# A change to a kernel

A Trainium2 kernel in Tile. Each change is traced through the code before it is run; then its result is given, and at the end why.

## The inputs

From the reference program:

~~~python
D_MODEL = 1024
BATCH = 1
SEQ = 512
DEPTH = 2
CTX_LEN = 256
GRID_W = 64
EXPAND = 2
D_INNER = EXPAND * D_MODEL
HG_KEY_DIM = 128
HG_HEADS = D_INNER // HG_KEY_DIM
HG_VAL_DIM = D_INNER // HG_HEADS
HG_CHUNK = 64
RG_BLOCK = 256
RG_HEADS = D_INNER // RG_BLOCK
RG_CONV_W = 4
RG_C = 8.0
N_HG = (DEPTH + 1) // 2
N_RG = DEPTH // 2
EPS = 1e-6
kernel_name = 'hybrid_hgrn2_rglru_prefix_dit'
F32 = jnp.float32
_drawn_inputs = setup_inputs
def setup_inputs(seed: int = 0) -> dict:
    key = jax.random.key(seed)
    ks = jax.random.split(key, 24)
    n = jax.random.normal
    D, E = D_MODEL, D_INNER
    u = jax.random.uniform(ks[21], (N_RG, 2, E), minval=0.9, maxval=0.999)
    s = u ** (1.0 / RG_C)
    return {
        'x': n(ks[0], (BATCH, SEQ, D), F32),
        'c': n(ks[1], (BATCH, D), F32),
        'ctx': n(ks[2], (BATCH, CTX_LEN, D), F32),
        'c_ctx': n(ks[3], (D,), F32),
        'ada_w': n(ks[4], (DEPTH, D, 3 * D), F32) * (0.5 * D ** -0.5),
        'ada_b': n(ks[5], (DEPTH, 3 * D), F32) * 0.02,
        'norm_g': 1.0 + 0.02 * n(ks[6], (DEPTH, D), F32),
        'final_norm_g': 1.0 + 0.02 * n(ks[7], (D,), F32),
        'hg_w_in': n(ks[8], (N_HG, D, 5 * E), F32) * D ** -0.5,
        'hg_lower_bounds': n(ks[9], (DEPTH + 1, E), F32) * 0.5,
        'hg_norm_g': 1.0 + 0.02 * n(ks[10], (N_HG, E), F32),
        'hg_w_out': n(ks[11], (N_HG, E, D), F32) * E ** -0.5,
        'rg_w_in': n(ks[12], (N_RG, D, 2 * E), F32) * D ** -0.5,
        'rg_conv_w': n(ks[13], (N_RG, RG_CONV_W, E), F32) * RG_CONV_W ** -0.5,
        'rg_conv_b': n(ks[14], (N_RG, E), F32) * 0.02,
        'rg_w_a': n(ks[15], (N_RG, 2, RG_HEADS, RG_BLOCK, RG_BLOCK), F32) * RG_BLOCK ** -0.5,
        'rg_b_a': n(ks[16], (N_RG, 2, E), F32) * 0.02,
        'rg_w_x': n(ks[17], (N_RG, 2, RG_HEADS, RG_BLOCK, RG_BLOCK), F32) * RG_BLOCK ** -0.5,
        'rg_b_x': n(ks[18], (N_RG, 2, E), F32) * 0.02,
        'rg_lambda': jnp.log(s) - jnp.log1p(-s),
        'rg_w_out': n(ks[19], (N_RG, E, D), F32) * E ** -0.5,
    }
def setup_inputs(seed=0):
    import zlib
    import numpy as np
    out = dict(_drawn_inputs(seed))
    spreads = {}
    factors = {'norm_g': 4.749,
     'final_norm_g': 8.62,
     'hg_lower_bounds': 8.0,
     'hg_norm_g': 8.0,
     'rg_b_a': 41.837,
     'rg_b_x': 30.854,
     'rg_conv_b': 3.24}
    for name, (base, spread) in spreads.items():
        noise = np.random.default_rng([zlib.crc32(name.encode()), seed]).standard_normal(out[name].shape)
        drawn = base * np.exp(spread * noise) if base else spread * noise
        out[name] = __import__('jax').numpy.asarray(drawn.astype(out[name].dtype))
    for name, factor in factors.items():
        out[name] = (out[name] * factor).astype(out[name].dtype)
    return out
~~~

## The kernel

This version passes the check below.

~~~python
from contextlib import ExitStack
import concourse.bass as bass
import concourse.tile as tile
from concourse import mybir
F32 = mybir.dt.float32
F32R = mybir.dt.float32r
U8 = mybir.dt.uint8
AF = mybir.ActivationFunctionType
ALU = mybir.AluOpType
PSUM = bass.MemoryType.PSUM
P = 128
CTX = 256
LAT = 512
NT = CTX + LAT
HN = NT // 2
ROWS, GW = 8, 64
DK = 8
NH = 16
NC = NT // P
NLEV = 7
NM = 5
RH = 8
EPS = 1e-6
_COLS = {}
_n = 0
for _name, _w in (("c", 16), ("ada_b0", 24), ("ada_b1", 24), ("norm_g", 16), ("final_g", 8), ("hg_lb", 48),
                  ("hg_g", 16), ("conv_w", 64), ("conv_b", 16), ("b_a", 32), ("b_x", 32), ("lam", 32)):
    _COLS[_name] = (_n, _w)
    _n += _w
NPRM = _n
NCST = 3 * P + 2 + 32 * NM
def view(t, off, dims):
    a = t[:]
    if isinstance(a, Nothing):
        return a
    return bass.AP(tensor=a.tensor, offset=a.offset + off, ap=[a.ap[0]] + [list(d) for d in dims])
def perm(ap):
    return ap.rearrange("p (w r) -> p r w", r=ROWS)
def grid(ap):
    return ap.rearrange("p (r w) -> p r w", w=GW)
class Nothing:
    def __call__(self, *a, **k):
        return self
    __getattr__ = __getitem__ = __call__
    def __iter__(self):
        return iter((self, self))
    def __enter__(self):
        return self
    def __exit__(self, *a):
        return False
class Weights:
    def __init__(self, nc, raw, hi, lo, aps, plan, ahead):
        self.nc, self.rp, self.hp, self.lp = nc, raw, hi, lo
        self.aps, self.plan, self.ahead = aps, plan, ahead
        self.taken, self.presplit = [], True
        self.nraw = self.nsplit = 0
        self.slots = {}
        self.raws, self.parts = {}, {}
    def load(self, upto):
        while self.nraw < min(upto, len(self.plan)):
            i = self.nraw
            kind, *key = self.plan[i]
            pl, tag, cols = self.slots.get(self.plan[i], (self.rp, "raw", 1024))
            t = pl.tile([P, cols], F32, name=f"raw{i}", tag=tag)[:, :1024]
            src = self.aps[kind]
            for j in key:
                src = src[j]
            self.nc.sync.dma_start(t, src)
            self.raws[i] = t
            self.nraw += 1
    def split(self, upto):
        while self.nsplit < min(upto, len(self.plan)):
            i = self.nsplit
            self.nsplit += 1
            if self.plan[i][0] == "ada":
                continue
            self.load(i + 1)
            hi = self.hp.tile([P, 1024], F32R, name=f"hi{i}", tag="hi")
            lo = self.lp.tile([P, 1024], F32R, name=f"lo{i}", tag="lo")
            r = self.raws.pop(i)
            self.nc.scalar.activation(hi, r, AF.Copy)
            self.nc.vector.tensor_tensor(lo, r, hi.bitcast(F32), ALU.subtract)
            self.parts[i] = (hi, lo)
    def get(self, *key):
        i = len(self.taken)
        self.taken.append(key)
        if self.plan is None:
            return Nothing()
        assert self.plan[i] == key, (self.plan[i], key)
        self.load(i + 1)
        self.split(i + 1)
        self.load(i + self.ahead)
        if self.presplit and i + 1 < len(self.plan) and self.plan[i + 1][0] != "ada":
            self.split(i + 2)
        return (self.raws if key[0] == "ada" else self.parts).pop(i)
def run_all(gen):
    for _ in gen or ():
        pass
def interleave(main, nsteps, filler, total):
    done, n = 0.0, 0
    for _ in main:
        n += 1
        while filler is not None and done < total * min(1.0, n / nsteps):
            try:
                done += next(filler)
            except StopIteration:
                filler = None
    run_all(filler)
def build(tc, ins, out, plan):
    nc = tc.nc
    PE, V, A, G = nc.tensor, nc.vector, nc.scalar, nc.gpsimd
    es = ExitStack()
    pool = lambda name, bufs=1, **k: es.enter_context(tc.tile_pool(name=name, bufs=bufs, **k))
    one = pool("one")
    dps = pool("dps", 4, space=PSUM)
    aps = pool("aps", 4, space=PSUM)
    rawp, hip, lop, blkp = pool("rawp", 2), pool("hip", 3), pool("lop", 3), pool("blkp")
    def dtile(name):
        return dps.tile([P, 512], F32, name=name, tag="d")
    def atile(name):
        return aps.tile([P, 512], F32, name=name, tag="a")
    names = {"ada": "ada", "in": "hgw", "v": "hgv", "out": "hgo", "rin": "rgi", "gate": "rgg", "rout": "rgo"}
    W = Weights(nc, rawp, hip, lop, {k: ins[n] for k, n in names.items()}, plan, 7)
    wget = W.get
    prm = one.tile([P, NPRM], F32, name="prm")
    nc.scalar.dma_start(prm, ins["prm"])
    cst = one.tile([P, NCST], F32, name="cst")
    nc.scalar.dma_start(cst, ins["cst"])
    masks = one.tile([P, NM, 32], U8, name="masks")
    ident, ones_d, ones_v = cst[:, 0:P], cst[:, P:2 * P], cst[:, 2 * P:3 * P]
    sel = cst[:, 3 * P:3 * P + 2]
    x1 = one.tile([P, DK, NT], F32, name="x1")
    for k in range(DK):
        nc.sync.dma_start(x1[:, k], ins["x"][:, k])
    V.tensor_copy(masks, cst[:, 3 * P + 2:].rearrange("p (l t) -> p l t", l=NM))
    def prm_(name, i=0, w=None):
        o, n = _COLS[name]
        return prm[:, o + i:o + i + (n if w is None else w)]
    epst = one.tile([P, 1], F32, name="epst")
    V.memset(epst, EPS)
    h_hi = one.tile([P, DK, NT], F32R, name="h_hi")
    h_lo = one.tile([P, DK, NT], F32R, name="h_lo")
    ada = [one.tile([P, 3, DK, 2], F32, name=f"ada{l}") for l in range(2)]
    amul = one.tile([P, DK, 2], F32, name="amul")
    sc = one.tile([P, DK, 32], F32, name="sc")
    V.memset(sc, 0.0)
    csig = one.tile([P, 16], F32, name="csig")
    A.activation(csig, prm_("c"), AF.Sigmoid)
    V.tensor_tensor(sc[:, :, 0:2], prm_("c").rearrange("p (k n) -> p k n", n=2),
                    csig.rearrange("p (k n) -> p k n", n=2), ALU.mult)
    lbt = one.tile([P, 6, 16], F32, name="lbt")
    lbs, oml = lbt[:, 4], lbt[:, 5]
    l3 = prm_("hg_lb").rearrange("p (r h) -> p r h", r=3)
    V.tensor_tensor(lbt[:, 3], l3[:, 0], l3[:, 1], ALU.max)
    V.tensor_tensor(lbt[:, 3], lbt[:, 3], l3[:, 2], ALU.max)
    for r in range(3):
        V.tensor_tensor(lbt[:, r], l3[:, r], lbt[:, 3], ALU.subtract)
    A.activation(lbt[:, 0:3], lbt[:, 0:3], AF.Exp)
    V.tensor_tensor(lbt[:, 3], lbt[:, 0], lbt[:, 1], ALU.add)
    V.tensor_tensor(lbt[:, 3], lbt[:, 3], lbt[:, 2], ALU.add)
    V.reciprocal(lbt[:, 3], lbt[:, 3])
    V.tensor_tensor(lbs, lbt[:, 0], lbt[:, 3], ALU.mult)
    V.tensor_scalar(oml, lbs, -1.0, 1.0, ALU.mult, ALU.add)
    spt = one.tile([P, 6, 32], F32, name="spt")
    sp4, sp8 = spt[:, 4], spt[:, 5]
    lam = prm_("lam")
    A.activation(spt[:, 0], lam, AF.Abs)
    A.activation(spt[:, 0], spt[:, 0], AF.Exp, scale=-1.0)
    V.tensor_scalar(spt[:, 1], spt[:, 0], 2.0, None, ALU.add)
    V.reciprocal(spt[:, 1], spt[:, 1])
    V.tensor_tensor(spt[:, 0], spt[:, 0], spt[:, 1], ALU.mult)
    V.tensor_tensor(spt[:, 1], spt[:, 0], spt[:, 0], ALU.mult)
    V.tensor_scalar(spt[:, 2], spt[:, 1], 2.0 / 17, 2.0 / 15, ALU.mult, ALU.add)
    for n in (13, 11, 9, 7, 5, 3, 1):
        V.tensor_tensor(spt[:, 2], spt[:, 2], spt[:, 1], ALU.mult)
        V.tensor_scalar(spt[:, 2], spt[:, 2], 2.0 / n, None, ALU.add)
    V.tensor_tensor(spt[:, 2], spt[:, 2], spt[:, 0], ALU.mult)
    V.tensor_scalar(spt[:, 3], lam, -1.0, 0.0, ALU.mult, ALU.max)
    V.tensor_tensor(spt[:, 2], spt[:, 2], spt[:, 3], ALU.add)
    V.tensor_scalar(sp4, spt[:, 2], 4.0, None, ALU.mult)
    V.tensor_scalar(sp8, spt[:, 2], -8.0, None, ALU.mult)
    def ada_block(l, b):
        ps = atile(f"ada{l}_{b}")
        for j in range(4):
            w = wget("ada", l, b, j)
            for k in range(2):
                PE.matmul(ps[32 * j:32 * j + 32, :], lhsT=sc[:, 2 * j + k, :], rhs=w[:, 512 * k:512 * k + 512],
                          start=k == 0, stop=k == 1, tile_position=(0, 32 * j))
            if j < 3:
                yield
        blk = blkp.tile([P, 512], F32, name=f"blk{l}_{b}", tag="blk")
        A.activation(blk, ps, AF.Copy)
        yield
        pt = atile(f"adat{l}_{b}")
        for m in range(4):
            PE.matmul(pt[:, 2 * m:2 * m + 2], lhsT=blk[:, P * m:P * m + P], rhs=sel,
                      start=m == 0, stop=m == 3, skip_group_check=True)
        b_ = prm_(f"ada_b{l}").rearrange("p (s d) -> p s d", s=3)
        for m in range(2):
            s, d = (m, 2 * b) if b < 4 else (2, 4 * (b - 4) + 2 * m)
            V.tensor_tensor(ada[l][:, s, d:d + 2, :], pt[:, 4 * m:4 * m + 4].rearrange("p (d n) -> p d n", n=2),
                            b_[:, s, d:d + 2][:, :, None].to_broadcast([P, 2, 2]), ALU.add)
        if b < 4:
            d = slice(2 * b, 2 * b + 2)
            V.scalar_tensor_tensor(amul[:, d], ada[l][:, 1, d], 1.0,
                                   prm_("norm_g", 8 * l + 2 * b, 2)[:, :, None].to_broadcast([P, 2, 2]),
                                   ALU.add, ALU.mult)
        yield
    def rstd_of(accs, cols, tag):
        n = cols // P
        pc = atile(f"ms{tag}")
        for c in range(n):
            for i, a in enumerate(accs):
                PE.matmul(pc[:, c:c + 1], lhsT=a[:, P * c:P * c + P], rhs=ones_d[:, 0:1], start=c == 0 and i == 0,
                          stop=c == n - 1 and i == len(accs) - 1, skip_group_check=True)
        r = one.tile([P, 8], F32, name=f"r{tag}", tag=f"r{tag}")
        A.activation(r[:, :n], pc[:, :n], AF.Sqrt, bias=epst, scale=1.0)
        V.reciprocal(r[:, :n], r[:, :n])
        outs = []
        for c0 in range(0, n, 3 if n == 6 else 4):
            m = 3 if n == 6 else 4
            pb = atile(f"rb{tag}_{c0}")
            for i in range(m):
                PE.matmul(pb[:, P * i:P * i + P], lhsT=r[:, c0 + i:c0 + i + 1].to_broadcast([P, P]), rhs=ident,
                          start=i == 0, stop=i == m - 1, skip_group_check=True)
            outs.append(pb[:, :P * m])
        return outs
    def sumsq(accs, tile_, k, c0, c1):
        e = k % len(accs)
        acc = accs[e][:, :c1 - c0]
        if k < len(accs):
            A.activation(acc, x1[:, k, c0:c1], AF.Square)
        else:
            t = tile_(f"sq{k}")[:, :c1 - c0]
            A.activation(t, x1[:, k, c0:c1], AF.Square)
            (V if e == 0 else G).tensor_tensor(acc, acc, t, ALU.add)
    def hchunk(l, k, rs, scr):
        sh = ada[l][:, 0]
        V.tensor_tensor(scr, x1[:, k], rs, ALU.mult)
        lat = scr[:, CTX:]
        A.activation(scr[:, :CTX], scr[:, :CTX], AF.Identity, scale=amul[:, k, 1:2], bias=sh[:, k, 1:2])
        A.activation(lat, lat, AF.Identity, scale=amul[:, k, 0:1], bias=sh[:, k, 0:1])
        if l == 0:
            A.activation(h_hi[:, k, :CTX], scr[:, :CTX], AF.Copy)
            A.activation(grid(h_hi[:, k, CTX:]), perm(lat), AF.Copy)
            V.tensor_tensor(h_lo[:, k, :CTX], scr[:, :CTX], h_hi[:, k, :CTX].bitcast(F32), ALU.subtract)
            V.tensor_tensor(grid(h_lo[:, k, CTX:]), perm(lat), grid(h_hi[:, k, CTX:].bitcast(F32)), ALU.subtract)
        else:
            A.activation(h_hi[:, k], scr, AF.Copy)
            V.tensor_tensor(h_lo[:, k], scr, h_hi[:, k].bitcast(F32), ALU.subtract)
    def mm3(ps, pairs, first=True, last=True):
        n = len(pairs)
        for i, (wh, wl, xh, xl) in enumerate(pairs):
            PE.matmul(ps, lhsT=wh, rhs=xh, start=first and i == 0, stop=False)
            PE.matmul(ps, lhsT=wh, rhs=xl, start=False, stop=False)
            PE.matmul(ps, lhsT=wl, rhs=xh, start=False, stop=last and i == n - 1)
    def hpairs(w, c, ks=range(DK)):
        return [(w[0][:, P * k:P * k + P], w[1][:, P * k:P * k + P], h_hi[:, k, c], h_lo[:, k, c]) for k in ks]
    l0 = ExitStack()
    p0 = lambda name, bufs=1: l0.enter_context(tc.tile_pool(name=name, bufs=bufs))
    qp, kdp, tp, ap_, sp, rp = p0("qp"), p0("kdp"), p0("tp"), p0("ap"), p0("sp"), p0("rp")
    qqp, kkp, gsp, ktp = p0("qqp", 2), p0("kkp", 2), p0("gsp", 2), p0("ktp", 3)
    vp, tmp = p0("vp", 3), p0("tmp", 4)
    halves = (slice(0, HN), slice(HN, NT))
    st = [{} for _ in range(NH)]
    def tmpt(name):
        return tmp.tile([P, HN], F32, name=name, tag="tmp")
    def in_evac(h, ty, half, ps):
        s = st[h]
        c = halves[half]
        sg = tmpt(f"sg{h}_{ty}_{half}")
        A.activation(sg, ps, AF.Sigmoid)
        if ty == 0:
            V.tensor_tensor(s["q"][:, c], ps, sg, ALU.mult)
        elif ty == 3:
            V.scalar_tensor_tensor(s["gs"][:, c], ps, prm_("hg_g", h, 1), sg, ALU.mult, ALU.mult)
        else:
            f = s["T0"][:, ty - 1, c]
            V.tensor_scalar(f, sg, oml[:, h:h + 1], lbs[:, h:h + 1], ALU.mult, ALU.add)
            V.tensor_scalar(s["KK"][:, ty - 1, c], f, -1.0, 1.0, ALU.mult, ALU.add)
    def in_tiles(h, ty):
        s = st[h]
        if ty == 0:
            s["q"] = qp.tile([P, NT], F32, name=f"q{h}", tag="q")
        elif ty == 1:
            s["T0"] = tp.tile([P, 2, NT], F32, name=f"T0_{h}", tag="T0")
            s["KK"] = kkp.tile([P, 2, NT], F32, name=f"KK{h}", tag="KK")
        elif ty == 3:
            s["gs"] = gsp.tile([P, NT], F32, name=f"gs{h}", tag="gs")
    def in_item(h, ty):
        w = wget("in", h, ty)
        in_tiles(h, ty)
        for half, c in enumerate(halves):
            ps = dtile(f"in{h}_{ty}_{half}")[:, :HN]
            mm3(ps, hpairs(w, c, range(4)), last=False)
            yield 1960.0
            mm3(ps, hpairs(w, c, range(4, 8)), first=False)
            in_evac(h, ty, half, ps)
            yield 1960.0
    def v_item(g):
        for u in range(2):
            st[2 * g + u]["V"] = vp.tile([P, NC, P], F32, name=f"V{2 * g + u}", tag="V")
        pss = [dtile(f"v{g}_{b}") for b in range(3)]
        for part in range(2):
            whi, wlo = (w.rearrange("p (k e) -> p k e", k=4) for w in wget("v", g, part))
            for c in range(NC):
                t = slice(P * c, P * c + P)
                ps = pss[c // 2][:, 256 * (c % 2):256 * (c % 2) + 256]
                for k in range(4):
                    kk = 4 * part + k
                    for i, (xh, w) in enumerate(((h_hi, whi), (h_hi, wlo), (h_lo, whi))):
                        PE.matmul(ps, lhsT=xh[:, kk, t], rhs=w[:, k],
                                  start=part == 0 and k == 0 and i == 0 and c % 2 == 0,
                                  stop=part == 1 and k == 3 and i == 2 and c % 2 == 1, skip_group_check=True)
                if part == 1 and c % 2 == 1:
                    b = c // 2
                    src = pss[b].rearrange("p (c e) -> p c e", c=2)
                    for u in range(2):
                        A.activation(st[2 * g + u]["V"][:, 2 * b:2 * b + 2], src[:, :, P * u:P * u + P], AF.Copy)
                yield 1300.0
    def out_item(heads, accs=None):
        ws = [wget("out", h) for h in heads]
        gate = ada[0][:, 2]
        for d in range(DK):
            e = slice(P * d, P * d + P)
            for half, c in enumerate(halves):
                ps = dtile(f"o{heads[0]}_{d}_{half}")[:, :HN]
                mm3(ps, [(w[0][:, e], w[1][:, e], st[h]["r"][0][:, c], st[h]["r"][1][:, c]) for h, w in zip(heads, ws)])
                for lo_, hi_, col in (((0, CTX, 1), (CTX, HN, 0)) if half == 0 else ((HN, NT, 0),)):
                    xs = x1[:, d, lo_:hi_]
                    V.scalar_tensor_tensor(xs, ps[:, lo_ - HN * half:hi_ - HN * half], gate[:, d, col:col + 1], xs,
                                           ALU.mult, ALU.add)
                yield 490.0 * len(heads)
            if accs is not None:
                sumsq(accs, lambda n: ktp.tile([P, NT], F32, name=n, tag="kt"), d, 0, NT)
    def kgather(KK, kt, B):
        n = NT // (2 * B)
        A.activation(view(kt, 0, [[2 * B, n], [B, 2], [1, B]]), view(KK, 0, [[2 * B, n], [NT + B, 2], [1, B]]), AF.Copy)
    def prep(h):
        s = st[h]
        QQ = s["QQ"] = qqp.tile([P, 2, NT], F32, name=f"QQ{h}", tag="QQ")
        kd = s["kd"] = kdp.tile([P, NT], F32, name=f"kd{h}", tag="kd")
        kt = s["kt"] = ktp.tile([P, NT], F32, name=f"kt{h}_0", tag="kt")
        V.tensor_tensor(kd, s["KK"][:, 0], s["KK"][:, 1], ALU.add)
        kgather(s["KK"], kt, 1)
        V.tensor_tensor(QQ[:, 0], s["q"], s["T0"][:, 1], ALU.mult)
        V.tensor_tensor(QQ[:, 1], s["q"], s["T0"][:, 0], ALU.mult)
    def hgrn(h):
        s = st[h]
        KK, QQ, kt = s["KK"], s["QQ"], s["kt"]
        At = ap_.tile([P, NC, P], F32, name=f"A{h}", tag="A")
        D = tmpt(f"D{h}").rearrange("p (c t) -> p c t", t=64)[:, :, :32]
        ps = atile(f"dg{h}")
        for c in range(NC):
            for g in range(4):
                t = slice(P * c + 32 * g, P * c + 32 * g + 32)
                PE.matmul(ps[32 * g:32 * g + 32, 32 * c:32 * c + 32], lhsT=s["kd"][:, t], rhs=s["q"][:, t],
                          start=c == 0, stop=c == NC - 1, skip_group_check=True, tile_position=(0, 32 * g))
        A.activation(D, ps[:, :32 * NC].rearrange("p (c t) -> p c t", c=NC), AF.Copy)
        yield
        T = s["T0"]
        for l in range(NLEV):
            B = 1 << l
            n = NT // (2 * B)
            m = NT // B
            ps = atile(f"lv{h}_{l}")
            w = 64 if B == 64 else 32
            for c in range(NC):
                for g in range(P // w):
                    o = P * c + w * g
                    if B < 32:
                        rhs = view(QQ, o, [[2 * B, 16 // B], [NT + B, 2], [1, B]])
                    elif g % 2 == 0:
                        rhs = QQ[:, 1, o + w:o + 2 * w]
                    else:
                        rhs = QQ[:, 0, o - w:o]
                    PE.matmul(ps[w * g:w * g + w, w * c:w * c + w], lhsT=kt[:, o:o + w], rhs=rhs, start=c == 0,
                              stop=c == NC - 1, skip_group_check=True, tile_position=(0, w * g))
            kv = view(KK, 0, [[2 * B, n], [NT + B, 2], [1, B]])
            V.tensor_tensor(kv, kv, view(T, 1, [[2, n], [m - 1, 2], [0, B]]), ALU.mult)
            if l < NLEV - 1:
                kt = ktp.tile([P, NT], F32, name=f"kt{h}_{l + 1}", tag="kt")
                kgather(KK, kt, 2 * B)
            T2 = tp.tile([P, 2, n], F32, name=f"T{l + 1}_{h}", tag=f"T{l + 1}")
            V.tensor_tensor(T2, view(T, 0, [[m, 2], [2, n]]), view(T, 1, [[m, 2], [2, n]]), ALU.mult)
            qv = view(QQ, 0, [[2 * B, n], [NT + B, 2], [1, B]])
            V.tensor_tensor(qv, qv, view(T, m + 1, [[2, n], [-m - 1, 2], [0, B]]), ALU.mult)
            psv = ps[:, :w * NC].rearrange("p (c t) -> p c t", c=NC)
            if B < 32:
                V.copy_predicated(D, masks[:, l][:, None, :].to_broadcast([P, NC, 32]), psv)
            else:
                for g in range(P // w):
                    q = slice(w * g, w * g + w)
                    k = slice(w * (g ^ 1), w * (g ^ 1) + w)
                    A.activation(At[q, :, k], psv[q], AF.Copy)
            if B == 16:
                for g in range(4):
                    q = slice(32 * g, 32 * g + 32)
                    A.activation(At[q, :, q], D[q], AF.Copy)
            T = T2
            yield
        for dr, cs in ((0, (0, 1, 2)), (1, (0, 1)), (0, (3, 4)), (1, (3, 4, 5))):
            ps = atile(f"kT{h}_{dr}_{cs[0]}")
            for i, c in enumerate(cs):
                PE.matmul(ps[:, P * i:P * i + P], lhsT=KK[:, dr, P * c:P * c + P], rhs=ident, is_transpose=True,
                          start=i == 0, stop=i == len(cs) - 1, skip_group_check=True)
            A.activation(KK[:, dr, P * cs[0]:P * (cs[-1] + 1)], ps[:, :P * len(cs)], AF.Copy)
        yield
        Vt = s["V"]
        S = sp.tile([P, 2, NC - 1, P], F32, name=f"S{h}", tag="S")
        chain = {0: [0, 1, 2, 3, 4, 5], 1: [1, 0, 5, 4, 3, 2]}
        slot = {(dr, c): i for dr in chain for i, c in enumerate(chain[dr][1:])}
        for part in ((0, 3), (3, 5)):
            for dr in range(2):
                ps = atile(f"U{h}_{dr}_{part[0]}")
                for i in range(part[0], part[1]):
                    c = chain[dr][i]
                    PE.matmul(ps[:, P * (i - part[0]):P * (i - part[0]) + P], lhsT=KK[:, dr, P * c:P * c + P],
                              rhs=Vt[:, c], start=i == part[0], stop=i == part[1] - 1, skip_group_check=True)
                for i in range(part[0], part[1]):
                    u = ps[:, P * (i - part[0]):P * (i - part[0]) + P]
                    if i == 0:
                        A.activation(S[:, dr, 0], u, AF.Copy)
                    else:
                        c = chain[dr][i]
                        V.scalar_tensor_tensor(S[:, dr, i], S[:, dr, i - 1], T[:, dr, c:c + 1], u, ALU.mult, ALU.add)
            yield
        rhi = rp.tile([P, NT], F32R, name=f"rhi{h}", tag=f"rhi{h % 2}")
        rlo = rp.tile([P, NT], F32R, name=f"rlo{h}", tag=f"rlo{h % 2}")
        s["r"] = (rhi, rlo)
        pos, sqs = [], []
        for half in range(2):
            ps = atile(f"o{h}_{half}")
            pos.append(ps[:, :HN])
            for i in range(3):
                c = 3 * half + i
                t = slice(P * c, P * c + P)
                po = ps[:, P * i:P * i + P]
                ops = [(Vt[:, c], At[:, c])]
                if c != 0:
                    ops.append((S[:, 0, slot[0, c]], QQ[:, 1, t]))
                if c != 1:
                    ops.append((S[:, 1, slot[1, c]], QQ[:, 0, t]))
                for j, (a, b) in enumerate(ops):
                    PE.matmul(po, lhsT=a, rhs=b, start=i == 0 and j == 0, stop=i == 2 and j == len(ops) - 1,
                              skip_group_check=True)
            sq = tmpt(f"sq{h}_{half}")
            A.activation(sq, ps[:, :HN], AF.Square)
            sqs.append(sq)
            yield
        rss = []
        for half in range(2):
            pm = atile(f"pm{h}_{half}")[:, :HN]
            PE.matmul(pm, lhsT=ones_v, rhs=sqs[half], start=True, stop=True)
            rs = tmpt(f"rs{h}_{half}")
            A.activation(rs, pm, AF.Sqrt, bias=epst, scale=1.0)
            rss.append(rs)
        yield
        for half, c in enumerate(halves):
            rs = rss[half]
            V.reciprocal(rs, rs)
            V.tensor_tensor(rs, rs, pos[half], ALU.mult)
            V.tensor_tensor(rs, rs, s["gs"][:, c], ALU.mult)
            n0 = CTX if half == 0 else 0
            if half == 0:
                A.activation(rhi[:, :CTX], rs[:, :CTX], AF.Copy)
                V.tensor_tensor(rlo[:, :CTX], rs[:, :CTX], rhi[:, :CTX].bitcast(F32), ALU.subtract)
            r0, r1 = (0, 2) if half == 0 else (2, 8)
            src = grid(rs[:, n0:])
            A.activation(perm(rhi[:, CTX:])[:, r0:r1], src, AF.Copy)
            V.tensor_tensor(perm(rlo[:, CTX:])[:, r0:r1], src, perm(rhi[:, CTX:].bitcast(F32))[:, r0:r1], ALU.subtract)
            yield
    HSTEPS = 15
    for i in range(16):
        W.slots["ada", 0, i // 4, i % 4] = ((rawp, "raw", 1024), (qqp, "QQ", 2 * NT), (kkp, "KK", 2 * NT))[i % 3]
    acc0 = kdp.tile([P, NT], F32, name="acc0", tag="kd")
    for k in range(DK):
        sumsq([acc0], lambda n: ktp.tile([P, NT], F32, name=n, tag="kt"), k, 0, NT)
    run_all(ada_block(0, 0))
    rs0 = qp.tile([P, NT], F32, name="rs0", tag="q")
    for i, pb in enumerate(rstd_of([acc0], NT, "h0")):
        (V.tensor_copy if i else lambda o, x: A.activation(o, x, AF.Copy))(rs0[:, halves[i]], pb)
    first, W.presplit = None, False
    for b in range(4):
        for k in (2 * b, 2 * b + 1):
            hchunk(0, k, rs0, ktp.tile([P, NT], F32, name=f"scr0_{k}", tag="kt"))
        if b < 3:
            run_all(ada_block(0, b + 1))
        if first is None:
            first = [(ty, half, wget("in", 0, ty) if half == 0 else None,
                      (dtile if ty < 2 else atile)(f"in0_{ty}_{half}")[:, :HN]) for ty in range(3) for half in range(2)]
        for k in (2 * b, 2 * b + 1):
            for ty, half, w, ps in first:
                w = w or first[2 * ty][2]
                mm3(ps, hpairs(w, halves[half], [k]), first=k == 0, last=k == DK - 1)
    W.ahead, W.presplit = 3, True
    for ty, half, _, ps in first:
        if half == 0:
            in_tiles(0, ty)
        in_evac(0, ty, half, ps)
    prep(0)
    def weave(gen, gens, every):
        side = chain_(gens)
        for i, x in enumerate(gen):
            yield x
            if i % every == every - 1:
                next(side, None)
        run_all(side)
    def chain_(gens):
        for g in gens:
            yield from g
    def head_in(h):
        yield from in_item(h, 0)
        yield from in_item(h, 1)
        yield from in_item(h, 2)
        prep(h)
        if h % 2 == 0:
            yield from v_item(h // 2)
        if h < NH - 1:
            yield from in_item(h, 3)
        if h % 2 and h >= 3:
            yield from out_item((h - 3, h - 2))
    def extra(h):
        if h in (1, 2):
            return [ada_block(0, 3 + h)]
        if 9 <= h <= 14:
            return [ada_block(1, h - 9)]
        return []
    for h in range(NH):
        if h == 0:
            fill, total = [v_item(0), in_item(0, 3), weave(head_in(1), extra(1), 3)], 54700.0
        elif h < NH - 1:
            fill, total = [weave(head_in(h + 1), extra(h + 1), 3)], 47000.0 if h < NH - 2 else 39200.0
        else:
            fill, total = [in_item(h, 3), out_item((h - 1,))], 15700.0
        interleave(hgrn(h), HSTEPS, chain_(fill), total)
    accs1 = [kdp.tile([P, NT], F32, name="acc1", tag="kd"), qp.tile([P, NT], F32, name="acc1b", tag="q")]
    run_all(out_item((NH - 1,), accs1))
    rs1 = sp.tile([P, NT], F32, name="rs1", tag="S")
    for i, pb in enumerate(rstd_of(accs1, NT, "h1")):
        (V.tensor_copy if i else lambda o, x: A.activation(o, x, AF.Copy))(rs1[:, halves[i]], pb)
    W.presplit = False
    segs = (slice(0, CTX), slice(CTX, NT))
    lat = segs[1]
    first = [(w, c, dtile(f"r0_{i}")[:, :c.stop - c.start])
             for w, cs in ((("rin", 0, 1, 0), (lat,)), (("rin", 0, 1, 1), (lat,)), (("rin", 0, 0, 0), segs))
             for w in [wget(*w)] for i, c in enumerate(cs)]
    for k in range(DK):
        hchunk(1, k, rs1, ktp.tile([P, NT], F32, name=f"scr1_{k}", tag="kt"))
        for w, c, ps in first:
            mm3(ps, hpairs(w, c, [k]), first=k == 0, last=k == DK - 1)
    W.presplit = True
    l0.close()
    l1 = ExitStack()
    p1 = lambda name, bufs=1: l1.enter_context(tc.tile_pool(name=name, bufs=bufs))
    xbp, xrp, ggp, yp = p1("xbp", 2), p1("xrp"), p1("ggp", 2), p1("yp", 3)
    cp = p1("cp", 4)
    rt = [{} for _ in range(RH)]
    gate1 = ada[1][:, 2]
    def g_evac(j, e, ps):
        s = rt[j]
        if e == 0:
            s["gs"] = ggp.tile([P, 2, LAT], F32, name=f"gg{j}", tag="gg")
        A.activation(s["gs"][:, e], ps, AF.Sigmoid)
        V.tensor_tensor(s["gs"][:, e], ps, s["gs"][:, e], ALU.mult)
    def conv(j, e, i, ps):
        s = rt[j]
        if e == 0 and i == 0:
            s["xb"] = xbp.tile([P, 2, NT], F32, name=f"xb{j}", tag="xb")
            s["xh"] = xrp.tile([P, 2, NT], F32R, name=f"xh{j}", tag="xh")
            s["xl"] = xrp.tile([P, 2, NT], F32R, name=f"xl{j}", tag="xl")
        xb = s["xb"][:, e]
        y = xb[:, segs[i]]
        n = segs[i].stop - segs[i].start
        cw = prm_("conv_w").rearrange("p (c t) -> p c t", t=4)[:, 2 * j + e]
        A.activation(y, ps, AF.Identity, scale=cw[:, 2:3], bias=prm_("conv_b", 2 * j + e, 1))
        for tap, sh in ((1, 1), (0, 2), (3, -1)):
            src, dst = (ps[:, :n - sh], y[:, sh:]) if sh > 0 else (ps[:, 1:], y[:, :n - 1])
            V.scalar_tensor_tensor(dst, src, cw[:, tap:tap + 1], dst, ALU.mult, ALU.add)
        if i == 1:
            A.activation(s["xh"][:, e], xb, AF.Copy)
            V.tensor_tensor(s["xl"][:, e], xb, s["xh"][:, e].bitcast(F32), ALU.subtract)
    def rin(j, es):
        for x, e in es:
            w = wget("rin", j, x, e)
            for i, c in enumerate(segs):
                if x == 1 and i == 0:
                    continue
                n = c.stop - c.start
                ps = dtile(f"r{j}_{x}_{e}_{i}")[:, :n]
                mm3(ps, hpairs(w, c, range(4)), last=False)
                yield 5.1 * n
                mm3(ps, hpairs(w, c, range(4, 8)), first=False)
                if x == 1:
                    g_evac(j, e, ps)
                else:
                    conv(j, e, i, ps)
                yield 5.1 * n
    ALL = ((1, 0), (1, 1), (0, 0), (0, 1))
    def mixer(j, groups):
        s = rt[j]
        yh = s["yh"] = yp.tile([P, 2, LAT], F32R, name=f"yh{j}", tag="yh")
        yl = s["yl"] = yp.tile([P, 2, LAT], F32R, name=f"yl{j}", tag="yl")
        for jcs in groups:
            comb = {}
            keys = [(d, jc) for jc in jcs for d in range(2)]
            for d, jc in keys:
                if d == 0:
                    whi, wlo = [w.rearrange("p (d x i e) -> p d x i e", d=2, x=2, i=2) for w in wget("gate", j, jc)]
                col = 16 * d + 2 * j + jc
                R = cp.tile([P, NT], F32, name=f"R{j}_{d}_{jc}", tag="R")
                Gt = cp.tile([P, NT], F32, name=f"G{j}_{d}_{jc}", tag="G")
                T = cp.tile([P, NT], F32, name=f"T{j}_{d}_{jc}", tag="T")
                comb[d, jc] = (R, Gt, T)
                for x, (dst, b) in enumerate(((R, "b_a"), (Gt, "b_x"))):
                    for half, c in enumerate(halves):
                        ps = atile(f"gt{j}_{d}_{jc}_{x}_{half}")[:, :HN]
                        mm3(ps, [(whi[:, d, x, i], wlo[:, d, x, i], s["xh"][:, i, c], s["xl"][:, i, c]) for i in range(2)])
                        A.activation(dst[:, c], ps, AF.Sigmoid, bias=prm_(b, col, 1), scale=1.0)
                    yield
                A.activation(T, R, AF.Tanh, scale=sp4[:, col:col + 1])
                V.tensor_tensor(Gt, Gt, s["xb"][:, jc], ALU.mult)
            for d, jc in keys:
                R, Gt, T = comb[d, jc]
                col = 16 * d + 2 * j + jc
                A.activation(R, R, AF.Exp, scale=sp8[:, col:col + 1])
                V.scalar_tensor_tensor(T, R, 1.0, T, ALU.add, ALU.mult)
                A.activation(R, T, AF.Identity, scale=-1.0, bias=1.0)
                V.scalar_tensor_tensor(T, T, -2.0, T, ALU.add, ALU.mult)
                yield
            for d, jc in keys:
                T = comb[d, jc][2]
                A.activation(T, T, AF.Sqrt, scale=-1.0)
            for d, jc in keys:
                R, Gt, T = comb[d, jc]
                V.tensor_tensor(Gt, Gt, T, ALU.mult)
                if d == 0:
                    V.tensor_tensor_scan(T, R, Gt, 0.0, ALU.mult, ALU.add)
                else:
                    rev = lambda t, a, b: view(t, b - 1, [[-1, b - a]])
                    V.tensor_tensor_scan(rev(T, 0, CTX), rev(R, 0, CTX), rev(Gt, 0, CTX), 0.0, ALU.mult, ALU.add)
                    V.tensor_tensor_scan(rev(T, CTX, NT), rev(R, CTX, NT), rev(Gt, CTX, NT), T[:, 0:1],
                                         ALU.mult, ALU.add)
                    y = T[:, CTX:]
                    V.tensor_tensor(y, y, comb[0, jc][2][:, CTX:], ALU.add)
                    V.tensor_tensor(y, y, s["gs"][:, jc], ALU.mult)
                    A.activation(yh[:, jc], y, AF.Copy)
                    V.tensor_tensor(yl[:, jc], y, yh[:, jc].bitcast(F32), ALU.subtract)
                yield
    def add_out(ps, d):
        xs = x1[:, d, CTX:]
        V.scalar_tensor_tensor(xs, ps, gate1[:, d, 0:1], xs, ALU.mult, ALU.add)
    def rout(j, presplit=True):
        s = rt[j]
        ws = [wget("rout", 2 * j)]
        W.presplit = presplit
        ws.append(wget("rout", 2 * j + 1))
        W.presplit = True
        for d in range(DK):
            e = slice(P * d, P * d + P)
            ps = dtile(f"ro{j}_{d}")
            mm3(ps, [(ws[u][0][:, e], ws[u][1][:, e], s["yh"][:, u], s["yl"][:, u]) for u in range(2)])
            add_out(ps, d)
            yield 1300.0
    for i, (w, c, ps) in enumerate(first):
        if i < 2:
            g_evac(0, i, ps)
        else:
            conv(0, 0, i - 2, ps)
    run_all(rin(0, ALL[3:]))
    for j in range(RH):
        fill, total = [], 0.0
        if j + 1 < RH:
            fill.append(rin(j + 1, ALL))
            total += 26000.0
        for i in {RH - 2: (), RH - 1: (j - 2, j - 1)}.get(j, (j - 1,)):
            if i >= 0:
                fill.append(rout(i, j < RH - 1))
                total += 10400.0
        last = j == RH - 1
        interleave(mixer(j, ((0,), (1,)) if last else ((0, 1),)), 16, chain_(fill), total)
    j = RH - 1
    s = rt[j]
    accs2 = [cp.tile([P, NT], F32, name=f"acc2{i}", tag="R")[:, :LAT] for i in range(2)]
    ws = [wget("rout", 2 * j + e) for e in range(2)]
    pss = [(dtile if d < 4 else atile)(f"ro{j}_{d}") for d in range(DK)]
    for u in range(2):
        for d in range(DK):
            e = slice(P * d, P * d + P)
            mm3(pss[d], [(ws[u][0][:, e], ws[u][1][:, e], s["yh"][:, u], s["yl"][:, u])], first=u == 0, last=u == 1)
            if u == 1:
                add_out(pss[d], d)
                sumsq(accs2, lambda n: cp.tile([P, NT], F32, name=n, tag="G"), d, CTX, NT)
    rs, = rstd_of(accs2, LAT, "f")
    for k in range(DK):
        o = cp.tile([P, NT], F32, name=f"fin{k}", tag="T")[:, :LAT]
        V.scalar_tensor_tensor(o, x1[:, k, CTX:], prm_("final_g", k, 1), rs, ALU.mult, ALU.mult)
        (nc.sync if k % 2 == 0 else nc.scalar).dma_start(out[:, k], o)
    l1.close()
    es.close()
    return W.taken
def _layout(inp):
    import numpy as np
    a = {k: np.asarray(v) for k, v in inp.items()}
    f = np.float32
    chan = lambda v: v.reshape(-1, P).T
    x = a["x"][0].reshape(ROWS, GW, 1024).transpose(1, 0, 2).reshape(LAT, 1024)
    xs = np.concatenate([a["ctx"][0], x], 0)
    o = {}
    o["x"] = xs.T.reshape(DK, P, NT).transpose(1, 0, 2)
    pr = {
        "c": np.stack([chan(a["c"][0]), chan(a["c_ctx"])], -1).reshape(P, 16),
        "ada_b0": chan(a["ada_b"][0]), "ada_b1": chan(a["ada_b"][1]),
        "norm_g": chan(a["norm_g"].reshape(-1)), "final_g": chan(a["final_norm_g"]),
        "hg_lb": chan(a["hg_lower_bounds"].reshape(-1)), "hg_g": chan(a["hg_norm_g"].reshape(-1)),
        "conv_w": a["rg_conv_w"][0].reshape(4, 16, P).transpose(2, 1, 0).reshape(P, 64),
        "conv_b": chan(a["rg_conv_b"].reshape(-1)), "b_a": chan(a["rg_b_a"].reshape(-1)),
        "b_x": chan(a["rg_b_x"].reshape(-1)), "lam": chan(a["rg_lambda"].reshape(-1)),
    }
    o["prm"] = np.concatenate([pr[k] for k in _COLS], 1)
    cst = np.zeros((P, NCST), f)
    cst[:, :P] = np.eye(P)
    cst[:, P:2 * P] = 1.0 / 1024
    cst[:, 2 * P:3 * P] = 1.0 / 128
    for j in range(4):
        for n in range(2):
            cst[32 * j + n, 3 * P + n] = 1.0
    i = np.arange(P)
    for l in range(NM):
        cst[:, 3 * P + 2 + 32 * l:3 * P + 34 + 32 * l] = ((i % 32 >> l)[:, None] ^ (i[:32] >> l)[None, :]) == 1
    o["cst"] = cst
    w = a["ada_w"].reshape(2, DK, P, 3, 1024)
    blocks = [np.concatenate([w[:, :, :, 0, 256 * b:256 * b + 256], w[:, :, :, 1, 256 * b:256 * b + 256]], -1)
              for b in range(4)]
    blocks += [w[:, :, :, 2, 512 * b:512 * b + 512] for b in range(2)]
    w = np.stack(blocks, 1)
    o["ada"] = w.reshape(2, 6, 4, 2, P, 512).transpose(0, 1, 2, 4, 3, 5).reshape(2, 6, 4, P, 1024)
    w = a["hg_w_in"][0].reshape(DK, P, 5, NH, P)
    o["hgw"] = w[:, :, [0, 2, 3, 4]].transpose(3, 2, 1, 0, 4).reshape(NH, 4, P, 1024)
    w = w[:, :, 1].reshape(2, 4, P, NH // 2, 2 * P)
    o["hgv"] = w.transpose(3, 0, 2, 1, 4).reshape(NH // 2, 2, P, 1024)
    o["hgo"] = a["hg_w_out"][0].reshape(NH, P, 1024)
    w = a["rg_w_in"][0].reshape(DK, P, 2, RH, 2, P)
    o["rgi"] = w.transpose(3, 2, 4, 1, 0, 5).reshape(RH, 2, 2, P, 1024)
    w = np.stack([a["rg_w_a"][0], a["rg_w_x"][0]], 1).reshape(2, 2, RH, 2, P, 2, P)
    o["rgg"] = w.transpose(2, 5, 4, 0, 1, 3, 6).reshape(RH, 2, P, 1024)
    o["rgo"] = a["rg_w_out"][0].reshape(16, P, 1024)
    return {k: np.ascontiguousarray(v) for k, v in o.items()}
def kernel(**inputs):
    import numpy as _np
    import concourse.bacc as _bacc
    from concourse.bass_utils import run_bass_kernel_spmd as _run
    nc = _bacc.Bacc("TRN2", target_bir_lowering=False, num_devices=1)
    arrays, ins = {}, {}
    for name, a in _layout(inputs).items():
        arrays[f"in_{name}_dram"] = a
        ins[name] = nc.dram_tensor(f"in_{name}_dram", a.shape, mybir.dt.from_np(a.dtype), kind="ExternalInput").ap()
    out = nc.dram_tensor("out_0_dram", (P, DK, LAT), F32, kind="ExternalOutput").ap()
    plan = build(Nothing(), Nothing(), Nothing(), None)
    with tile.TileContext(nc) as tc:
        with tc.manual_schedule():
            build(tc, ins, out, plan)
    r = _run(nc, [arrays], core_ids=[0])
    o = _np.asarray(r.results[0]["out_0_dram"])
    o = o.transpose(2, 1, 0).reshape(GW, ROWS, 1024).transpose(1, 0, 2)
    return _np.ascontiguousarray(o.reshape(1, LAT, 1024))
~~~

## The check

Each version is built for the chip and then run in the instruction-level simulator with its race detector on. The run must end, and the outputs must be finite and agree with the reference within bounds. A version can fail by a data race, a semaphore race, a deadlock, NaN or inf, wrong values, a read of memory that it has not written, or a refusal by the build. The simulator fills memory that was never written with NaN and refuses most reads of bytes that still belong to an earlier tile. Tile gives a tile its slot at its first write; tiles of one tag take their slots in the order in which the code first writes them, while other ready work may be reordered; a deadlock over slots is found when the kernel is built.

## Change 1, to the kernel above

~~~diff
--- before.py
+++ after.py
@@ -96,11 +96,11 @@
 def run_all(gen):
     for _ in gen or ():
         pass
-def interleave(main, nsteps, filler, total):
-    done, n = 0.0, 0
-    for _ in main:
-        n += 1
-        while filler is not None and done < total * min(1.0, n / nsteps):
+def interleave(main, weight, filler, total):
+    done, n = 0.0, 0.0
+    for w in main:
+        n += w
+        while filler is not None and done < total * min(1.0, n / weight):
             try:
                 done += next(filler)
             except StopIteration:
@@ -357,7 +357,7 @@
                 PE.matmul(ps[32 * g:32 * g + 32, 32 * c:32 * c + 32], lhsT=s["kd"][:, t], rhs=s["q"][:, t],
                           start=c == 0, stop=c == NC - 1, skip_group_check=True, tile_position=(0, 32 * g))
         A.activation(D, ps[:, :32 * NC].rearrange("p (c t) -> p c t", c=NC), AF.Copy)
-        yield
+        yield 1.5
         T = s["T0"]
         for l in range(NLEV):
             B = 1 << l
@@ -398,14 +398,14 @@
                     q = slice(32 * g, 32 * g + 32)
                     A.activation(At[q, :, q], D[q], AF.Copy)
             T = T2
-            yield
+            yield 4.0 - 0.3 * l
         for dr, cs in ((0, (0, 1, 2)), (1, (0, 1)), (0, (3, 4)), (1, (3, 4, 5))):
             ps = atile(f"kT{h}_{dr}_{cs[0]}")
             for i, c in enumerate(cs):
                 PE.matmul(ps[:, P * i:P * i + P], lhsT=KK[:, dr, P * c:P * c + P], rhs=ident, is_transpose=True,
                           start=i == 0, stop=i == len(cs) - 1, skip_group_check=True)
             A.activation(KK[:, dr, P * cs[0]:P * (cs[-1] + 1)], ps[:, :P * len(cs)], AF.Copy)
-        yield
+        yield 2.0
         Vt = s["V"]
         S = sp.tile([P, 2, NC - 1, P], F32, name=f"S{h}", tag="S")
         chain = {0: [0, 1, 2, 3, 4, 5], 1: [1, 0, 5, 4, 3, 2]}
@@ -424,7 +424,7 @@
                     else:
                         c = chain[dr][i]
                         V.scalar_tensor_tensor(S[:, dr, i], S[:, dr, i - 1], T[:, dr, c:c + 1], u, ALU.mult, ALU.add)
-            yield
+            yield 1.5
         rhi = rp.tile([P, NT], F32R, name=f"rhi{h}", tag=f"rhi{h % 2}")
         rlo = rp.tile([P, NT], F32R, name=f"rlo{h}", tag=f"rlo{h % 2}")
         s["r"] = (rhi, rlo)
@@ -447,7 +447,7 @@
             sq = tmpt(f"sq{h}_{half}")
             A.activation(sq, ps[:, :HN], AF.Square)
             sqs.append(sq)
-            yield
+            yield 0.8
         rss = []
         for half in range(2):
             pm = atile(f"pm{h}_{half}")[:, :HN]
@@ -455,7 +455,7 @@
             rs = tmpt(f"rs{h}_{half}")
             A.activation(rs, pm, AF.Sqrt, bias=epst, scale=1.0)
             rss.append(rs)
-        yield
+        yield 1.5
         for half, c in enumerate(halves):
             rs = rss[half]
             V.reciprocal(rs, rs)
@@ -469,8 +469,8 @@
             src = grid(rs[:, n0:])
             A.activation(perm(rhi[:, CTX:])[:, r0:r1], src, AF.Copy)
             V.tensor_tensor(perm(rlo[:, CTX:])[:, r0:r1], src, perm(rhi[:, CTX:].bitcast(F32))[:, r0:r1], ALU.subtract)
-            yield
-    HSTEPS = 15
+            yield 3.5
+    HW = 1.5 + 28.0 - 6.3 + 2.0 + 3.0 + 1.6 + 1.5 + 7.0
     for i in range(16):
         W.slots["ada", 0, i // 4, i % 4] = ((rawp, "raw", 1024), (qqp, "QQ", 2 * NT), (kkp, "KK", 2 * NT))[i % 3]
     acc0 = kdp.tile([P, NT], F32, name="acc0", tag="kd")
@@ -510,16 +510,18 @@
         for g in gens:
             yield from g
     def head_in(h):
+        outs = out_item((h - 3, h - 2)) if h % 2 and h >= 3 else None
         yield from in_item(h, 0)
+        if h == NH - 1:
+            yield from outs
         yield from in_item(h, 1)
         yield from in_item(h, 2)
         prep(h)
         if h % 2 == 0:
             yield from v_item(h // 2)
         if h < NH - 1:
+            yield from outs or ()
             yield from in_item(h, 3)
-        if h % 2 and h >= 3:
-            yield from out_item((h - 3, h - 2))
     def extra(h):
         if h in (1, 2):
             return [ada_block(0, 3 + h)]
@@ -533,7 +535,7 @@
             fill, total = [weave(head_in(h + 1), extra(h + 1), 3)], 47000.0 if h < NH - 2 else 39200.0
         else:
             fill, total = [in_item(h, 3), out_item((h - 1,))], 15700.0
-        interleave(hgrn(h), HSTEPS, chain_(fill), total)
+        interleave(hgrn(h), HW, chain_(fill), total)
     accs1 = [kdp.tile([P, NT], F32, name="acc1", tag="kd"), qp.tile([P, NT], F32, name="acc1b", tag="q")]
     run_all(out_item((NH - 1,), accs1))
     rs1 = sp.tile([P, NT], F32, name="rs1", tag="S")
@@ -617,7 +619,7 @@
                         ps = atile(f"gt{j}_{d}_{jc}_{x}_{half}")[:, :HN]
                         mm3(ps, [(whi[:, d, x, i], wlo[:, d, x, i], s["xh"][:, i, c], s["xl"][:, i, c]) for i in range(2)])
                         A.activation(dst[:, c], ps, AF.Sigmoid, bias=prm_(b, col, 1), scale=1.0)
-                    yield
+                    yield 0.4
                 A.activation(T, R, AF.Tanh, scale=sp4[:, col:col + 1])
                 V.tensor_tensor(Gt, Gt, s["xb"][:, jc], ALU.mult)
             for d, jc in keys:
@@ -627,7 +629,7 @@
                 V.scalar_tensor_tensor(T, R, 1.0, T, ALU.add, ALU.mult)
                 A.activation(R, T, AF.Identity, scale=-1.0, bias=1.0)
                 V.scalar_tensor_tensor(T, T, -2.0, T, ALU.add, ALU.mult)
-                yield
+                yield 2.0
             for d, jc in keys:
                 T = comb[d, jc][2]
                 A.activation(T, T, AF.Sqrt, scale=-1.0)
@@ -646,7 +648,7 @@
                     V.tensor_tensor(y, y, s["gs"][:, jc], ALU.mult)
                     A.activation(yh[:, jc], y, AF.Copy)
                     V.tensor_tensor(yl[:, jc], y, yh[:, jc].bitcast(F32), ALU.subtract)
-                yield
+                yield 3.0
     def add_out(ps, d):
         xs = x1[:, d, CTX:]
         V.scalar_tensor_tensor(xs, ps, gate1[:, d, 0:1], xs, ALU.mult, ALU.add)
@@ -678,7 +680,7 @@
                 fill.append(rout(i, j < RH - 1))
                 total += 10400.0
         last = j == RH - 1
-        interleave(mixer(j, ((0,), (1,)) if last else ((0, 1),)), 16, chain_(fill), total)
+        interleave(mixer(j, ((0,), (1,)) if last else ((0, 1),)), 23.2, chain_(fill), total)
     j = RH - 1
     s = rt[j]
     accs2 = [cp.tile([P, NT], F32, name=f"acc2{i}", tag="R")[:, :LAT] for i in range(2)]
~~~

### Trace

1. The diff, hunk by hunk.
- `interleave`: progress becomes a sum of yielded weights over `weight`; no buffer named.
- `hgrn`: the bare yields become 1.5, `4.0 - 0.3 * l`, 2.0, 1.5, 0.8, 1.5, 3.5. This moves filler work relative to tags `a`, `tmp`, `kt`, `KK`, `T0`, `rhi0/1`, `rlo0/1`.
- `HW` replaces `HSTEPS`.
- `head_in`: `out_item` moves ahead of `in_item(h, 3)` for odd h from 3 to 13, and behind `in_item(15, 0)` for h = 15. Weight order and tags `raw`, `hi`, `lo`, `d` are touched.
- The hgrn call passes `HW`.
- `mixer`: yields 0.4, 2.0, 3.0, and the call passes 23.2. Tags `xh`, `xl`, `yh`, `hi`, `lo` are touched.

2. Do the weights add up, and is any yield left bare? `for w in main: n += w` would raise on None. `hgrn` has sites dg, level, kT, U, o, pm and final, all with numbers. `mixer` has three sites, all with numbers. The sum in `hgrn` is 1.5 + 21.7 + 2.0 + 3.0 + 1.6 + 1.5 + 7.0 = 38.3, which is `HW`. The mixer gives 8*0.4 + 4*2 + 4*3 = 23.2, the same for one or two groups. Bare yields of `ada_block` pass only through `next(side, None)` or `run_all`. A rounding shortfall at the end is covered by `run_all(filler)`.

3. Does the weight plan still match? `build` runs first with `Nothing` and plan None, then for real. Pacing uses only Python floats, identical in both, so `assert self.plan[i] == key` holds. `outs = out_item(...)` is a generator, so its `wget` calls happen at its first `next`, at the new place in both runs. `yield from outs or ()` parses as `yield from (outs or ())`; h = 15 uses `outs` once and skips the later branch.

4. Are r tiles ready before the earlier `out_item`? `head_in(h)` runs beside `hgrn(h-1)` and reads r of h-3 and h-2. For h = 3 these are heads 0 and 1; for h = 15 heads 12 and 13. All were written in earlier `interleave` calls, which end before this one begins.

5. Does the one-slot tag `rhi{h % 2}` lock? `hgrn(h-1)` first writes its rhi after the pm yield, at weight 31.3. Filler target there is 47000*31.3/38.3 = 38410. Odd h emits 23520 for three in-items, then 16 groups of 980; fifteen reach 38220, below target, so the sixteenth comes too and all reads of r(h-3) precede the new write. In the old order three groups were still to come. For h = 15 the outs end at 23520 against a target of 32036. Closed, with more margin than before.

6. The gate: `ada[0][:, 2]` is written by `ada_block(0, 4)` and `(0, 5)`, woven with heads 1 and 2 and completed by `run_all(side)`. The first `out_item` is in `head_in(3)`, later. At heads 9, 11 and 13 the last ada step now falls among out groups; it writes `ada[1]` and perhaps `amul`, neither of which `out_item` reads.

7. Single-slot inputs of the next head. The first filler call, at weight 1.5, targets 1841 and emits one 1960 unit, so for its slot `q(h)` waits only on reads already emitted, those of `prep` and of the dg matmuls. `T0(h)` is written after 7840, long after level 0 of the previous head. `prep(h)` comes past 23520, a target first passed at weight 21.0, after level 5. By then level 6's kt exists; with `kt{h}_0` that is two live of three. `KK`, `QQ` and `gs` have two slots each, and those of h-2 are finished.

8. Late inputs. For h = 0, `st["V"]` must exist at weight 25.2: target 35989 is past the 15600 of `v_item(0)`. `gs` for head 0 is complete at 23440 against 44700 at the final step. For head 15, `in_item(15, 3)` needs 7840 against 12830. All exist.

9. PSUM tag `a`: an open ada accumulator with both `pos` tiles makes three, leaving one for pm, whose Sqrt is emitted before the next pm. Four suffice. Tag `tmp`: rs0, rs1 and a filler `sg` make three.

10. Tags `hi` and `lo`, three slots, in the new head order. The first out `get` presplits the second, and the second presplits the next in-weight: three live. The next split comes only after all 16 groups. For h = 15, `in(15,0)`'s matmuls precede the second out split. Ada weights skip the split and none is taken inside an `out_item`.

11. Mixer for j below 7. In the gate phase the target reaches 3.2/23.2*36400 = 5021, so only weight (1,0) of `rin` is taken, ending at 5222. At `gate(j,1)` live parts are rin (1,0), gate 1 and presplit rin (1,1): three. `xh(j+1)` is written after 10445, past all gate reads of `xh(j)`. `rout(j-1)` starts after 26112, with no gate weight open. `yh` has three slots.

12. Last mixer: does `rout(6)` start before `gate(7,1)` is taken? If so, `get` of the gate would presplit `rout` 14 while `rout` 12, 13 and the gate are live: four parts for three slots. The group boundary is at n = 11.6, target 20800*n/23.2, while `rout(5)` has done exactly 8*1300 = 10400. Everything hangs on rounding. Four additions of 0.4 give 1.6; then 3.6; then 3.6 + 2 is a tie that goes to the even double, which is the literal 5.6; then 8.6 and 11.6 with no further error. 23.2 is exactly twice that double, so the ratio is 0.5, the target 10400.0, and `done < ...` is false.

13. So `gate(7,1)` is taken first, as before. It splits itself and `rout` 12. Next, 12 splits 13 (three live), and `W.presplit = presplit` with False stops a fourth. In the first group gate, 10 and 11 make three likewise. Closed.

14. Arithmetic: each x1 slice still gets its out pairs in the same head order, and no operand, shape or engine changes. Layer-1 norms read x1 after all outs.

15. Weighing: no fault was found. The riskiest point is the split-part count at the group boundary of the last mixer, closed by `done < total * min(1.0, n / weight)` being false at exactly 10400. The riskiest moved read, r in `out_item`, is earlier than the slot's reuse. The forecast is a pass.

Verdict before the run: it passes the check (chance of passing: 92 in 100).

### Result

The version passed the check.

## Why change 1 passed

A near version deadlocked:

~~~text
DeadlockException: Deadlock detected!
Tile raw144_12418 (needed by I-12419, InstDMACopy from kernel.py::68) is waiting for a slot of tag 'raw' of pool 'rawp' (bufs=2); all of that tag's slots are held by raw142_11899, raw143_12156.
Tile o12_6_1_12103 (needed by I-12104, InstMatmult from kernel.py::254) is waiting for a slot of tag 'd' of pool 'dps' (bufs=4); all of that tag's slots are held by o12_4_1_12064, o12_5_0_12072, o12_5_1_12081, o12_6_0_12089.
Tile rhi14_11999 (needed by I-12060, InstActivation from kernel.py::466) is waiting for a slot of tag 'rhi0' of pool 'rp' (bufs=1); all of that tag's slots are held by rhi12_10517.
[cut]
~~~

From that version to this one:

~~~diff
--- before.py
+++ after.py
@@ -511,5 +511,8 @@
             yield from g
     def head_in(h):
+        outs = out_item((h - 3, h - 2)) if h % 2 and h >= 3 else None
         yield from in_item(h, 0)
+        if h == NH - 1:
+            yield from outs
         yield from in_item(h, 1)
         yield from in_item(h, 2)
@@ -517,7 +520,6 @@
         if h % 2 == 0:
             yield from v_item(h // 2)
-        elif h >= 3:
-            yield from out_item((h - 3, h - 2))
         if h < NH - 1:
+            yield from outs or ()
             yield from in_item(h, 3)
     def extra(h):
~~~

The fragile place is the one-slot tag `rhi{h % 2}`: `hgrn(14)` writes rhi14 into the slot of rhi12, which `out_item((12, 13))` still reads. What keeps it right is `if h == NH - 1:` with `yield from outs` directly after `in_item(h, 0)`. The out groups then end at 7840 + 15680 = 23520, while the pacing target just before the first rhi14 write is 39200*31.3/38.3 = 32036, so every reader is issued before the write.

The near version put the outs after `prep(h)`. By 32036 only nine of 16 groups (23520 + 9*980 = 32340) were issued. The message agrees: rhi14's write, I-12060, precedes o12_4_1's tile. It waits for rhi12, whose remaining readers are seven groups. Four of them, o12_4_1 to o12_6_0, hold all four `d` slots, and o12_6_1 waits. Their evacuations on `V` likely stand behind the `rlo` subtraction, which needs rhi14; raw144 is a further waiter. That closes the cycle.

The original kernel left three groups in heads 3 to 13 (43867 against 31360 + 13*980 = 44100) and two in head 15 (36587 against 23520 + 14*980 = 37240). Those fit in four `d` slots, which likely protected it. The rule, a one-slot tag freed only after its last reader, comes from the message and code.

On a chip. No chip run of this version is shown, and a pass in the simulator leaves that open.

The trace in hindsight. The forecast was right, and step 5 decided it with correct counts, though it never says why three late groups were harmless before: four `d` slots hold them.

Step 7, "a target first passed at weight 21.0": true only for total 47000. `prep(1)` comes at 46960 of 54700, past weight 31.3, and `prep(15)` now comes only at 39200, the end. Its "targets 1841" is likewise 2142 for h = 0 and 1535 beside head 15.

Step 8, "target 35989": 54700*25.2/38.3 = 35991. Its "44700" is 44703 and its "12830" rounds to 12831. None of these changes the conclusion.

Step 11 uses the total 36400 for every j below 7. That total holds only for j from 1 to 5; for j = 0 and j = 6 no `rout` is in the filler and the total is 26000, so the gate-phase target is 3586. Weight (1,0) still ends at 5222, so the conclusion stands.

The pass settles the doubt over the exact tie in step 12 and the `hi`/`lo` counts for this build. No step rested on left-out lines.

To carry over. When pacing or filler order changes around a one-slot tile, count how many reader groups are still unissued at the next write of that tag, and compare them with the PSUM slots those readers need while their evacuations queue behind that write.
